# A change to a kernel

A Trainium2 kernel in raw Bass. Each change is traced through the code before it is run; then its result is given, and at the end why.

## The inputs

From the reference program:

~~~python
D_MODEL = 1024
BATCH = 1
SEQ = 256
DEPTH = 2
MIX_A = D_MODEL // 2
RET_HEADS = 4
RET_HEAD_DIM = (D_MODEL - MIX_A) // RET_HEADS
RET_WIDTH = RET_HEADS * RET_HEAD_DIM
IN_COLS = 2 * MIX_A + 4 * RET_WIDTH
CONV_WIDTH = 31
RET_CHUNK = 128
ROPE_BASE = 10000.0
S5_GROUP = 16
S5_GROUPS = D_MODEL // S5_GROUP
S5_STATE = 64
D_FF = 4 * D_MODEL
N_EVEN = (DEPTH + 1) // 2
N_ODD = DEPTH // 2
EPS = 1e-6
N_A_LAYERS = DEPTH // 2
N_B_LAYERS = DEPTH - N_A_LAYERS
SSM_EXPAND = 2
D_INNER = SSM_EXPAND * D_MODEL
SSM_HEAD_DIM = 64
SSM_HEADS = D_INNER // SSM_HEAD_DIM
SSM_GROUPS = 4
SSM_HPG = SSM_HEADS // SSM_GROUPS
D_STATE = 128
CONV_WIDTH_2 = 4
CONV_CH = D_INNER + 2 * SSM_GROUPS * D_STATE
SSM_IN = D_INNER + CONV_CH + SSM_HEADS
CHUNK = 128
ATT_HEADS = 16
KV_HEADS = 4
HEAD_DIM = 64
Q_PER_KV = ATT_HEADS // KV_HEADS
ATT_WIDTH = ATT_HEADS * HEAD_DIM
KV_WIDTH = KV_HEADS * HEAD_DIM
WINDOW = 128
BLOCK = WINDOW
ROPE_THETA = 10000.0
PLE_DIM = 256
def setup_inputs(seed=0):
    out = dict(first_inputs(seed))
    for name, value in second_inputs(seed + 1).items():
        if name != "x":
            out[name + "_2"] = value
    return out
def setup_inputs(seed=0):
    import zlib
    import numpy as np
    out = dict(_drawn_inputs(seed))
    spreads = {}
    factors = {'conv_b': 8.0,
     'cln_g': 5.84,
     'cln_b': 8.0,
     's5_lam_re': 64.0,
     'ssm_conv_b_2': 2.882,
     'kv_norm_w_2': 7.831,
     'k_norm_w_2': 8.0,
     'attn_norm_w_2': 8.0,
     'q_norm_w_2': 8.0,
     'attn_sinks_2': 64.0,
     'ple_norm_w_2': 8.0}
    for name, (base, spread) in spreads.items():
        noise = np.random.default_rng([zlib.crc32(name.encode()), seed]).standard_normal(out[name].shape)
        drawn = base * np.exp(spread * noise) if base else spread * noise
        out[name] = jnp.asarray(drawn.astype(out[name].dtype))
    for name, factor in factors.items():
        out[name] = (out[name] * factor).astype(out[name].dtype)
    return out
~~~

## The kernel

This version passes the check below. Parts that the changes do not touch are left out, as marked.

~~~python
from contextlib import ExitStack
import numpy as np
import concourse.bass as bass
from concourse import mybir
F32 = mybir.dt.float32
F32R = mybir.dt.float32r
I32 = mybir.dt.int32
ALU = mybir.AluOpType
ACT = mybir.ActivationFunctionType
AX = mybir.AxisListType
P = 128
D = 1024
DT = D // P
T = 256
# ... lines 15 to 22 left out
FT = FF // P
# ... lines 24 to 52 left out
SHIFT_M, SCALE_M, GATE_M, SHIFT_F, SCALE_F, GATE_F = range(6)
# ... lines 54 to 97 left out
STACKS = [
# ... lines 99 to 101 left out
    [("cln_g", 4), ("cln_b", 4), ("norm_f", 8), ("ssm_norm_w_2", 8), ("kv_norm_w_2", 8), ("attn_norm_w_2", 8),
     ("ple_norm_w_2", 16), ("ssm_gnorm_w_2", 16), ("c", 8), ("k_norm_w_2", 1), ("q_norm_w_2", 1)],
]
def weight_plan():
# ... lines 106 to 120 left out
    phase("ssm_out", [("ssm_out", k, n) for k in range(2) for n in range(4)])
# ... lines 122 to 126 left out
    phase("attn_out", [("attn_out", 0, n) for n in range(4)])
# ... lines 128 to 130 left out
SPLIT_LO = {"fc1_0": "vector", "glu": "vector", "fc1_1": "vector", "fc2_1": "vector", "xbc": "vector", "z": "vector",
            "ssm_out": "vector", "ple_gate_0": "vector", "q": "vector", "gate": "vector",
            "attn_out": "vector", "ple_gate_1": "vector"}
SPLIT_SETS = (("fc1_0", 8), ("glu", 4), ("fc1_1", 8), ("fc2_1", 16), ("xbc", 8), ("ssm_out", 16), ("ple_gate_0", 8), ("q", 8),
              ("attn_out", 8), ("ple_gate_1", 8))
# ... lines 136 to 150 left out
def program(nc, dram, out):
    plan, first_block = weight_plan()
# ... lines 153 to 157 left out
    with ctx:
# ... lines 159 to 166 left out
        def sem(name):
            return ctx.enter_context(nc.semaphore(name))
# ... lines 169 to 175 left out
        gains = sb("gains", [P, 4, DT])
        xT = sb("xT", [P, DT, T])
        hT = sb_both("hT", [P, DT, T])
        sq = sb_both("sq", [P, DT, T])
        rstd = sb("rstd", [P, T])
# ... lines 181 to 184 left out
        hid = big[:, :].rearrange("p (t n) -> p t n", t=FT)
# ... lines 186 to 206 left out
        def col(name, n=None):
            for s, rows in enumerate(STACKS):
                at = 0
                for row, count in rows:
                    if row == name:
                        return cols[:, s, at:at + count] if n is None else cols[:, s, at + n:at + n + 1]
                    at += count
            raise KeyError(name)
        def mod(layer, which, n=None):
# ... lines 216 to 222 stand in the diff
        s5_near = w_high_plain[:, :, :, :].rearrange("p s a b -> p s (a b)").rearrange("p s (q x) -> p s q x", q=4)
        const_here = sem("const_here")
        tables_here = sem("tables_here")
        w_high_ready = sem("w_high_ready")
        w_low_vector = sem("w_low_vector")
# ... lines 228 to 235 left out
        x_ready = sem("x_ready")
# ... lines 237 to 245 left out
        sq_ready = sem("sq_ready")
        stat_ready = sem("stat_ready")
        rstd_ready = sem("rstd_ready")
        hn_ready = sem("hn_ready")
# ... lines 250 to 337 left out
        zs_ready = sem("zs_ready")
        y_psum = sem("y_psum")
        y_skipped = sem("y_skipped")
        y_gated = sem("y_gated")
        group_sq = sem("group_sq")
        group_stat = sem("group_stat")
# ... lines 344 to 349 stand in the diff
        qk2_stat = sem("qk2_stat")
        qk2_rstd = sem("qk2_rstd")
        qk2_normed = sem("qk2_normed")
        qk2_swapped = sem("qk2_swapped")
        qk2_ready = sem("qk2_ready")
        k_both_ready = sem("k_both_ready")
# ... lines 356 to 417 left out
        h_perm = mix_flat.rearrange("p (k n) -> p k n", k=DT)
        h_rows = big[0:NCH, :].rearrange("s (g j c) -> s g j c", g=GROUPS, j=L)
        u_in = hT[:, :, :].rearrange("p a b -> p (a b)").rearrange("p (g s) -> p g s", g=GROUPS)
        state, at = carve(more, 0, 2, GROUPS, NCH)
        e_rows = [more[:, 4096 + 512 * n:4608 + 512 * n] for n in range(2)]
        turns_in = [sq[:, :, :].rearrange("p a b -> p (a b)").rearrange("p (t x) -> p t x", t=4),
# ... lines 424 to 441 left out
        ple_prod, at = carve(more, at, DT, T)
# ... lines 443 to 483 left out
        ple_gate, at = carve(ada_w_flat, at, 2, 2 * T)
# ... lines 485 to 494 left out
        ready, left, first_unit = [], [], {}
# ... lines 496 to 499 left out
        def units(phase, blocks_each, leaves):
            first_unit[phase] = len(ready)
            for n, leave in enumerate(leaves):
                ready.append(first_block.get(phase, 0) + (n + 1) * blocks_each)
                left.append(leave)
        units("w_in", 1, [(sg_ready, 1), (a_ready, 1), (sg_ready, 2), (a_ready, 2)]
              + [(qk_copied, n + 1) for n in range(4)] + [(v_ready, 1), (v_ready, 2), (g_ready, 1), (g_ready, 2)])
        units("w_out", 1, [(x_ready, n + 1) for n in range(4)])
        units("fc1_0", 1, [(hid_relu, n + 1) for n in range(16)])
        units("fc2_0", 4, [(x_ready, 4 + n + 1) for n in range(4)])
        units("s5_in", 1, [(s5_e, n + 1) for n in range(8)])
        units("s5_out", 2, [(s5_z, n + 1) for n in range(4)])
        units("glu", 1, [x for n in range(4) for x in ((glu_sig, n + 1), (glu_mul, n + 1))])
        units("fc1_1", 1, [(hid_relu, 16 + n + 1) for n in range(16)])
        units("fc2_1", 4, [(x_ready, 12 + n + 1) for n in range(4)])
        units("xbc", 1, [(xbc_copied, n + 1) for n in range(XBC_UNITS)])
        units("z", 1, [(zs_ready, n + 1) if kind == "z" else (group_rstd_ready, n + 1) for kind, n in Z_UNITS])
        for n in range(8):
            ready[first_unit["z"] + Z_UNITS.index(("z", n))] = first_block["z"] + n + 1
        units("ssm_out", 1, [(x_ready, 20 + n + 1) for n in range(4)])
        for n in range(4):
            ready[first_unit["ssm_out"] + n] += 4
        for layer, version in ((0, 7), (1, 9)):
            if layer == 1:
                units("kv", 1, [(qk2_copied, 1), (v2_ready, 1)])
                units("q", 1, [(qk2_copied, 2 + n) for n in range(4)])
                units("gate", 1, [(g2_ready, n + 1) if kind == "gate" else (o_ready, n + 1) for kind, n in ATT_UNITS])
                for n in range(4):
                    ready[first_unit["gate"] + ATT_UNITS.index(("gate", n))] = first_block["gate"] + n + 1
                units("attn_out", 1, [(x_ready, 28 + n + 1) for n in range(4)])
# ... lines 530 to 536 stand in the diff
            return PS[u % FIRST_BANKS] if u < first else PS[(u - first) % BANKS]
        def left_before(u):
            first = first_unit["s5_in"]
            if u < first:
                return left[u - FIRST_BANKS] if u >= FIRST_BANKS else None
            return left[u - BANKS] if u >= first + BANKS else None
        block = ctx.enter_context(nc.Block())
        @block.sync
        def _(sp):
            sp.dma_start(const[:, 0:FIRST], dram["const"][:, 0:FIRST]).then_inc(const_here, 16)
            sp.dma_start(cols[:, :, :], dram["cols"]).then_inc(cols_here, 16)
            sp.dma_start(xT[:, :, :], dram["x"]).then_inc(x_here, 16)
# ... lines 549 to 614 left out
        def _(act):
# ... lines 616 to 621 left out
            def round_to(end):
                while split_next[0] < len(split_order) and split_order[split_next[0]] < end:
                    c = split_next[0]
                    b = split_order[c]
                    act.wait_ge(w_here[b % RING], here[b])
                    near_read = b - first_block["glu"]
                    if near_read in (0, 1):
                        act.wait_ge(blocks_done, first_block["glu"] - 2 * (1 - near_read))
                    elif c >= 2:
                        act.wait_ge(blocks_done, split_order[c - 2] + 1)
                    for half in range(2):
                        ks = slice(4 * half, 4 * half + 4)
                        nc.scalar.activation(w_high[:, c % 2, ks], ring[:, b % RING, ks], ACT.Copy)\
                            .then_inc(w_high_ready, 1)
                    split_next[0] += 1
            def round_tiles(dst, src, bias=None):
                if bias is None:
                    ins = nc.scalar.activation(rounded(dst), src, ACT.Copy)
                else:
                    ins = nc.scalar.activation(rounded(dst), src, ACT.Identity, bias=bias, scale=1.0)
                ins.then_inc(a_high, 1)
            def round_normed(count):
                for k in range(DT):
                    act.wait_ge(hn_ready, count + k + 1)
                    round_tiles(sq[:, k], hT[:, k])
            def unit(phase, n):
                u = first_unit[phase] + n
                round_to(ready[u] + 1)
                act.wait_ge(blocks_done, ready[u])
                return pair(bank_of(u))
# ... lines 652 to 654 left out
            nc.scalar.activation(c_spread[:, :, PIECES - 1], col("c"), ACT.Silu).then_inc(c_ready, 1)
            def log_and_exp():
                nc.scalar.preload_act_table_set("natural_log_exp_and_others")
            normed_before = (0, 8, 16, 24, 32, 32, 40, 48, 64)
            def norm_squares(i, version):
                log_and_exp()
                for p in range(4):
                    if version == 0:
                        act.wait_ge(x_here, 16)
                    else:
                        act.wait_ge(x_ready, 4 * (version - 1) + p + 1)
                    if p == 0 and i > 0:
                        act.wait_ge(stat_ready, i)
                    nc.scalar.activation(squares(i)[:, 2 * p:2 * p + 2], xT[:, 2 * p:2 * p + 2], ACT.Square)\
                        .then_inc(sq_ready, 1)
            def norm_rstd(i):
                act.wait_ge(stat_ready, i + 1)
                if i > 0:
                    act.wait_ge(hn_ready, normed_before[i])
                link(nc.scalar.activation(lnv[:, :], STAT[:, 0:T], ACT.Ln, bias=eps, scale=1.0 / D))
                nc.scalar.activation(rstd[:, :], lnv[:, :], ACT.Exp, scale=-0.5).then_inc(rstd_ready, 1)
            def norm_stats(i, version):
                norm_squares(i, version)
                norm_rstd(i)
            def shift(i, layer, which):
                for k in range(DT):
                    act.wait_ge(hn_ready, 8 * i + k + 1)
                    dst, src = hT[:, k], hT[:, k]
# ... lines 683 to 685 left out
                    nc.scalar.activation(dst, src, ACT.Identity, bias=mod(layer, which, k), scale=1.0)\
# ... lines 687 to 695 left out
            norm_stats(0, 0)
# ... lines 697 to 699 left out
            for j in range(2):
                ps = unit("w_in", 2 * j)
                if j:
                    act.wait_ge(a_ready, 1)
                nc.scalar.activation(sgate, ps, ACT.Sigmoid).then_inc(sg_ready, 1)
                modulation_row(PIECES + 2 * j)
                modulation_row(PIECES + 2 * j + 1)
            for j in range(4):
                ps = unit("w_in", 4 + j)
# ... lines 709 to 712 left out
            for j in range(2):
                ps = unit("w_in", 8 + j)
                nc.scalar.activation(vnat[:, :, NB * j:NB * j + NB], ps, ACT.Copy).then_inc(v_ready, 1)
                modulation_row(PIECES + 8 + j)
            for j in range(2):
                ps = unit("w_in", 10 + j)
                nc.scalar.activation(gsilu[:, 2 * j:2 * j + 2], ps, ACT.Silu).then_inc(g_ready, 1)
                modulation_row(PIECES + 10 + j)
            log_and_exp()
            for h in range(HEADS):
                act.wait_ge(ret_psum, h + 1)
                nc.scalar.activation(ret[:, h], MISC[2][:, 0:T], ACT.Copy)
                nc.scalar.activation(ret_sq[:, h % 2], MISC[2][:, 0:T], ACT.Square).then_inc(ret_copied, 1)
# ... lines 726 to 736 left out
            nc.scalar.activation(sq[:, 0:MT], conv, ACT.Square).then_inc(cen_sq, 1)
            act.wait_ge(ln_psum, 2)
            link(nc.scalar.activation(lnv[:, :], STAT[:, 0:T], ACT.Ln, bias=eps, scale=1.0 / MIX))
            nc.scalar.activation(rstd[:, :], lnv[:, :], ACT.Exp, scale=-0.5).then_inc(ln_rstd, 1)
            act.wait_ge(s5_args, 1)
            nc.scalar.activation(s5_mag, s5_a, ACT.Exp).then_inc(s5_fun, 1)
            for k in range(MT):
                act.wait_ge(ln_scaled, k + 1)
                nc.scalar.activation(mixT[:, k], conv[:, k], ACT.Silu, bias=col("cln_b", k), scale=1.0)\
# ... lines 746 to 749 left out
            def relu_unit(phase, n):
                nc.scalar.activation(hid[:, 2 * n:2 * n + 2], unit(phase, n), ACT.Relu).then_inc(hid_relu, 1)
            def square_unit(n):
                act.wait_ge(hid_relu, n + 1)
                a = hid[:, 2 * n:2 * n + 2]
                nc.scalar.activation(a, a, ACT.Square).then_inc(hid_ready, 1)
# ... lines 756 to 772 left out
            for p in range(4):
                modulation_row(24 + p)
                if p == 2:
                    round_to(first_block["fc1_0"] + 2)
            norm_stats(1, 1)
            for k in range(DT):
                act.wait_ge(hn_ready, 8 * 1 + k + 1)
                round_tiles(sq[:, k], hT[:, k], mod(0, SHIFT_F, k))
# ... lines 781 to 808 left out
            nc.scalar.activation(shrink[:, :, 1:NCH], s5_a.unsqueeze(2).to_broadcast([P, GROUPS, NCH - 1]), ACT.Exp,
# ... lines 810 to 812 left out
            norm_stats(2, 2)
# ... lines 814 to 821 left out
            def copy_e(n):
                act.wait_ge(blocks_done, ready[first_unit["s5_in"] + n])
# ... lines 824 to 827 left out
            for n in range(8):
                if n < 7:
                    copy_e(n + 1)
                ps = bank_of(first_unit["s5_in"] + n)
# ... lines 832 to 836 left out
            def copy_states(n):
                act.wait_ge(turned_out, n + 1)
                if n >= 2:
                    act.wait_ge(blocks_done, ready[first_unit["s5_out"] + n - 2])
# ... lines 841 to 845 left out
            def gelu(n):
                act.wait_ge(blocks_done, ready[first_unit["s5_out"] + n])
                dst = z_cols[:, n // 2, :, 64 * (n % 2):64 * (n % 2) + 64].rearrange("p j (a c) -> p a j c", c=GC)
                src = bank_of(first_unit["s5_out"] + n)[:, :].rearrange("p (a j c) -> p a j c", a=4, j=L)
                nc.scalar.activation(dst, src, ACT.Gelu_apprx_tanh).then_inc(s5_z, 1)
            def round_z(half):
                for n in (2 * half, 2 * half + 1):
                    act.wait_ge(z_ready, 2 * half + 2)
                    round_tiles(sq[:, 2 * n:2 * n + 2], mixT[:, 2 * n:2 * n + 2])
# ... lines 855 to 861 left out
            round_to(first_block["glu"] + 1)
# ... lines 863 to 867 left out
            for n in range(4):
                ps = unit("glu", 2 * n)
                if n:
                    act.wait_ge(glu_mul, n)
                nc.scalar.activation(glu_gate, ps, ACT.Sigmoid).then_inc(glu_sig, 1)
            round_to(first_block["fc1_1"] + 1)
            norm_stats(3, 3)
            for k in range(DT):
                act.wait_ge(hn_ready, 8 * 3 + k + 1)
                round_tiles(sq[:, k], hT[:, k], mod(1, SHIFT_F, k))
            for n in range(17):
                if n < 16:
                    relu_unit("fc1_1", n)
                if n >= 1:
                    act.wait_ge(hid_ready, 16 + n)
                    round_tiles(hid_high[:, 2 * n - 2:2 * n], hid[:, 2 * n - 2:2 * n])
            round_to(first_block["xbc"] + 1)
            act.wait_ge(small_here, 16)
            nc.scalar.activation(rounded(dt_w_high), dt_w, ACT.Copy).then_inc(dt_w_rounded, 1)
            norm_stats(4, 4)
# ... lines 888 to 890 left out
            norm_stats(5, 5)
            round_normed(32)
            act.wait_ge(pad_zero, 1)
            for m in range(XBC_UNITS):
                ps = unit("xbc", m)
# ... lines 896 to 900 left out
                for i in range(2):
                    tile = 16 + 2 * m + i if m < 4 else 2 * (m - 4) + i
                    ins = nc.scalar.activation(convolved[:, m % 2, T * i:T * i + T], ps[:, i], ACT.Copy,
                                               scale=col("ssm_conv_w_2", 72 + tile))
# ... lines 905 to 910 left out
                def silu(m):
                    act.wait_ge(xbc_conv, m + 1)
                    for i in range(2):
                        tile = 16 + 2 * m + i if m < 4 else 2 * (m - 4) + i
                        dst = bc_tiles[:, 2 * m + i] if m < 4 else xs[:, tile]
                        ins = nc.scalar.activation(dst, convolved[:, m % 2, T * i:T * i + T], ACT.Silu,
                                                   bias=col("ssm_conv_b_2", tile), scale=1.0)
# ... lines 918 to 921 left out
            log_and_exp()
# ... lines 923 to 925 left out
            def group_squared(g):
# ... lines 927 to 929 left out
                nc.scalar.activation(group_squares[:, 4 * (g % 2):4 * (g % 2) + 4], xs[:, 4 * g:4 * g + 4], ACT.Square)\
                    .then_inc(group_sq, 1)
            def group_root(g):
# ... lines 933 to 935 left out
                ps = bank_of(first_unit["z"] + Z_UNITS.index(("group", g)))
# ... lines 937 to 939 left out
            def round_group(g):
                for t in range(4 * g, 4 * g + 4):
                    act.wait_ge(y_ready, t + 1)
                    round_tiles(y_high[:, t], xs[:, t])
            decays(0)
            decays(1)
            for n in range(8):
                ps = unit("z", Z_UNITS.index(("z", n)))
                nc.scalar.activation(zs[:, 2 * n:2 * n + 2], ps, ACT.Silu).then_inc(zs_ready, 1)
                log_and_exp()
# ... lines 950 to 954 left out
                if n == 6:
                    round_to(first_block["ssm_out"] + 1)
# ... lines 957 to 960 left out
            round_to(first_block["ssm_out"] + 2)
            group_squared(3)
            group_root(2)
            round_to(first_block["ssm_out"] + 3)
            round_group(2)
# ... lines 966 to 986 stand in the diff
            def head_norm(m):
                ps = unit("kv", 0) if m == 0 else unit("q", m - 1)
                if m >= 2:
                    act.wait_ge(qk2_stat, m - 1)
                nc.scalar.activation(head_sq2[:, 2 * (m % 2):2 * (m % 2) + 2], ps, ACT.Square)
                nc.scalar.activation(qk2[:, 2 * m:2 * m + 2], ps, ACT.Copy).then_inc(qk2_copied, 1)
                if m == 0:
                    ps = unit("kv", 1)
# ... lines 995 to 1026 left out
            def round_output(t):
                act.wait_ge(o_ready, t + 1)
                round_tiles(att_high[:, t], mixT[:, t])
            def gate_silu(n):
                nc.scalar.activation(g2[:, 2 * n:2 * n + 2], unit("gate", ATT_UNITS.index(("gate", n))), ACT.Silu)\
                    .then_inc(g2_ready, 1)
                log_and_exp()
# ... lines 1034 to 1037 left out
                    gate_silu((t + 1) // 2)
                if t + 1 < ATT_TILES:
                    exponents(t + 1)
                copy_turned(t)
                if t >= 2:
                    round_output(t - 2)
# ... lines 1044 to 1050 stand in the diff
                                     ACT.Copy).then_inc(out_copied, 1)
        @block.tensor
        def _(pe):
            def start_unit(phase, n):
                u = first_unit[phase] + n
                if left_before(u):
# ... lines 1057 to 1091 left out
            def project(phase, n, x, arrived=None, unit=None):
                ps = pair(start_unit(phase, n if unit is None else unit))
# ... lines 1094 to 1114 left out
            def swept(phase, n, unit=None):
                b = first_block[phase] + n
                ps = pair(start_unit(phase, n if unit is None else unit))
                high, low = w_high[:, split_place[b] % 2], rounded(ring[:, b % RING])
                x_high, x_low = rounded(sq[:, :, :]), rounded(hT[:, :, :])
# ... lines 1120 to 1165 left out
                if n < ADA_PIECES:
                    turn, slot = divmod(n - PIECES, ADA_SLOTS)
                    pe.wait_ge(ada_here[slot], 16 * (turn + 1))
                    last = partial_rows(piece, ada_slots[slot])
                last.then_inc(ada_parts, 1)
# ... lines 1171 to 1177 stand in the diff
                for k in range(DT):
                    if k % 2 == 0:
# ... lines 1180 to 1186 stand in the diff
            pe.wait_ge(c_ready, 1)
            for n in range(PIECES):
                pe.wait_ge(ada0_here[n // 2], 32)
                w = (big, more)[n // 4][:, 2048 * (n % 4):2048 * (n % 4) + 2048]
                last = partial_rows(n, w.rearrange("p (k n) -> p k n", k=KB))
# ... lines 1192 to 1197 left out
            for n in range(8):
                project("w_in", n, (hT,), h_arrived(0) if n == 0 else None)
                modulation(PIECES + n)
            for n in range(8, 10):
                project_tokens("w_in", n, hT)
                modulation(PIECES + n)
            for n in range(10, 12):
                project("w_in", n, (hT,))
                modulation(PIECES + n)
            pe.wait_ge(mods_ready, 1)
            pe.wait_ge(rstd_ready, 1)
# ... lines 1209 to 1244 left out
            for k in range(MT):
                last = nc.tensor.matmul(STAT[:, 0:T], ones, sq[:, k], start=(k == 0), stop=(k == MT - 1))
# ... lines 1247 to 1255 left out
            norm_stats(1)
# ... lines 1257 to 1288 left out
            for n in range(16):
                if n == 0:
                    swept("fc1_0", 0)
                else:
                    project("fc1_0", n, (sq, hT))
# ... lines 1294 to 1308 left out
            for n in range(4):
                project_deep("fc2_0", n, 4, (hid,), lambda k: pe.wait_ge(hid_ready, k // 2 + 1) if k % 2 == 0 else None,
                             after_block)
            norm_stats(2)
# ... lines 1313 to 1402 left out
            for n in range(8):
                project("glu", n, (sq, mixT), split_arrived("glu", 2) if n == 0 else None)
            norm_stats(3)
            for n in range(16):
                if n == 0:
                    swept("fc1_1", 0)
                else:
                    project("fc1_1", n, (sq, hT))
            for n in range(4):
                project_deep("fc2_1", n, 4, (hid_high, hid), split_arrived("fc2_1", 2))
            norm_stats(4)
            norm_stats(5)
# ... lines 1415 to 1422 left out
            def spread(t):
                if t >= 2:
                    pe.wait_ge(seg_ready, t - 1)
                for h in range(2):
                    one_hot = ident[0:SSM_HEADS, 2 * t + h:2 * t + h + 1].to_broadcast([SSM_HEADS, P])
# ... lines 1428 to 1450 left out
            for m in range(XBC_UNITS):
                if m == 0:
                    swept("xbc", 0)
                else:
                    project("xbc", m, (sq, hT))
                if m == 0:
                    pe.wait_ge(small_here, 16)
                    pe.wait_ge(dt_w_low, 1)
                    for i in range(TT):
                        for k in range(KB):
                            for n, (x, w) in enumerate(((sq, dt_w_high), (hT, dt_w_high), (sq, dt_w))):
# ... lines 1462 to 1490 left out
            for n in range(8):
                project("z", n, (sq, hT), unit=Z_UNITS.index(("z", n)))
# ... lines 1493 to 1503 left out
            for kb in range(2):
                for n in range(4):
                    if kb == 0:
                        banks.append(pair(start_unit("ssm_out", n)))
                    arrived = split_arrived("ssm_out") if n == 0 else None
                    block_products("ssm_out", 4 * kb + n, (lambda k: arrived(KB * kb + k)) if arrived else None,
# ... lines 1510 to 1514 left out
            def embedding(layer, norm):
                w = start_block(f"ple_proj_{layer}", 0).rearrange("p a b -> p (a b)").rearrange(
                    "p (k n) -> p k n", k=PLE // P)
                pe.wait_ge(p_here, 16)
                for n in range(4):
                    ps = pair(start_unit(f"ple_proj_{layer}", n))
                    for i in range(2):
                        for k in range(PLE // P):
# ... lines 1523 to 1532 stand in the diff
            norm_stats(7)
            def head_stats(m):
                pe.wait_ge(qk2_copied, m + 1)
                if m >= 2:
                    pe.wait_ge(qk2_rstd, m - 1)
# ... lines 1538 to 1574 left out
            project("kv", 0, (mixT,), lambda k: pe.wait_ge(hn_ready, 48 + k + 1))
            project_tokens("kv", 1, mixT)
            head_stats(0)
            for n in range(4):
                if n == 0:
                    swept("q", 0)
                else:
                    project("q", n, (sq, hT))
# ... lines 1583 to 1585 left out
            def gate(n):
                project("gate", n, (sq, hT), unit=ATT_UNITS.index(("gate", n)))
# ... lines 1588 to 1598 left out
            for n in range(4):
                project("attn_out", n, (att_high, mixT), split_arrived("attn_out") if n == 0 else None)
            embedding(1, 8)
            for n in range(4):
                ps = pair(start_unit("final", n))
                pe.wait_ge(x_ready, 4 * 8 + n + 1)
                for t in range(TT):
                    for i in range(2):
                        last = nc.tensor.transpose(ps[:, t, P * i:P * i + P], xT[:, 2 * n + i, P * t:P * t + P], ident)
                last.then_inc(x_psum, 1)
        @block.vector
        def _(dve):
# ... lines 1611 to 1620 left out
            def lower_to(end):
                while split_next[0] < len(split_order) and split_order[split_next[0]] < end:
                    c = split_next[0]
                    b = split_order[c]
                    for half in range(2):
                        dve.wait_ge(w_high_ready, 2 * c + half + 1)
                        ks = slice(4 * half, 4 * half + 4)
                        w = ring[:, b % RING, ks]
                        nc.vector.tensor_tensor(rounded(w), w, w_high[:, c % 2, ks], ALU.subtract)\
                            .then_inc(w_low_vector, 1)
                    split_next[0] += 1
            def lower_tiles(name, n, full, high):
                dve.wait_ge(a_high, SET_BASE[name] + n + 1)
                nc.vector.tensor_tensor(rounded(full), full, rounded(high), ALU.subtract).then_inc(a_low, 1)
            def unit(phase, n):
                u = first_unit[phase] + n
                lower_to(ready[u] + 1)
                dve.wait_ge(blocks_done, ready[u])
                return pair(bank_of(u))
            dve.wait_ge(const_here, 16)
            dve.wait_ge(cols_here, 16)
            def modulation(g):
# ... lines 1643 to 1649 left out
                nc.vector.tensor_tensor(mods[:, g * n:g * n + n], src, col("ada_b")[:, g * n:g * n + n],
                                        ALU.add).then_inc(mods_ready, 1)
            def gain(i):
                layer, which = i // 2, (SCALE_M, SCALE_F)[i % 2]
                dve.wait_ge(mods_ready, 3 * layer + (1, 3)[i % 2])
                link(nc.vector.scalar_tensor_tensor(out=gains[:, i], in0=mod(layer, which), scalar=1.0,
                                                    in1=col("norm_g")[:, 8 * i:8 * i + 8], op0=ALU.add, op1=ALU.mult))
            def normed(i, gain_col):
                dve.wait_ge(rstd_ready, i + 1)
                for k in range(DT):
                    nc.vector.scalar_tensor_tensor(out=hT[:, k], in0=xT[:, k], scalar=gain_col(k), in1=rstd[:, :],
                                                   op0=ALU.mult, op1=ALU.mult).then_inc(hn_ready, 1)
            def residual(phase, gate, first=0, last=4):
                for n in range(first, last):
                    ps = unit(phase, n)
                    for i in range(2):
                        k = 2 * n + i
                        ins = nc.vector.scalar_tensor_tensor(out=xT[:, k], in0=ps[:, i], scalar=gate(k), in1=xT[:, k],
                                                             op0=ALU.mult, op1=ALU.add)
                    ins.then_inc(x_ready, 1)
# ... lines 1670 to 1674 left out
            for j in range(2):
                dve.wait_ge(sg_ready, j + 1)
                ps = unit("w_in", 2 * j + 1)
                nc.vector.tensor_tensor(apad[:, 2 * j:2 * j + 2, PAD:PAD + T], ps, sgate, ALU.mult).then_inc(a_ready, 1)
            dve.wait_ge(a_ready, 2)
            def taps(first, last):
                for tap in range(first, last):
                    for k in range(MT):
                        w = col("conv_w", 4 * tap + k)
                        if tap == 0:
                            step(nc.vector.tensor_scalar(conv[:, k], apad[:, k, 0:T], w, col("conv_b", k),
# ... lines 1686 to 1695 left out
            def rotate(j):
                dve.wait_ge(qk_copied, j + 1)
                a, b = qk[:, 2 * j:2 * j + 2], qk_swap[:, 2 * j:2 * j + 2]
                nc.vector.tensor_tensor(a, a, table("rope_cos").unsqueeze(1).to_broadcast([P, 2, T]), ALU.mult)
                link(nc.vector.tensor_tensor(b, b, table("rope_sin").unsqueeze(1).to_broadcast([P, 2, T]), ALU.mult))
# ... lines 1701 to 1728 left out
            nc.vector.tensor_tensor(conv, conv, mean.to_broadcast([P, MT, T]), ALU.subtract).then_inc(centred, 1)
# ... lines 1730 to 1736 left out
            def lower_next():
                lower_to(split_order[split_next[0]] + 1)
# ... lines 1739 to 1791 left out
            def s5_inputs_scaled(between):
                dve.wait_ge(braw_here, 16)
                shape = [P, GROUPS, GC]
                f = tuple(x.unsqueeze(2).to_broadcast(shape) for x in (s5_fr, s5_fi))
# ... lines 1796 to 1864 left out
            dve.wait_ge(rstd_ready, 2)
            for k in range(DT):
                nc.vector.scalar_tensor_tensor(out=hT[:, k], in0=xT[:, k], scalar=gains[:, 1, k:k + 1],
                                               in1=rstd[:, :], op0=ALU.mult, op1=ALU.mult).then_inc(hn_ready, 1)
            for k in range(DT):
                dve.wait_ge(a_high, SET_BASE["fc1_0"] + k + 1)
                nc.vector.scalar_tensor_tensor(out=rounded(hT[:, k]), in0=hT[:, k], scalar=mod(0, SHIFT_F, k),
                                               in1=rounded(sq[:, k]), op0=ALU.add, op1=ALU.subtract).then_inc(a_low, 1)
# ... lines 1873 to 1968 left out
            lower_to(first_block["glu"] + 1)
            for n in range(2):
                lower_tiles("glu", n, mixT[:, 2 * n:2 * n + 2], sq[:, 2 * n:2 * n + 2])
            dve.wait_ge(z_psum, 3)
            nc.vector.tensor_copy(z_tiles(1, 0), z_turned(0)).then_inc(z_ready, 1)
            for n in range(2, 4):
                lower_tiles("glu", n, mixT[:, 2 * n:2 * n + 2], sq[:, 2 * n:2 * n + 2])
            for n in range(4):
                lower_to(first_block["glu"] + 2 * n + 2)
                dve.wait_ge(glu_sig, n + 1)
                ps = unit("glu", 2 * n + 1)
                if n >= 1:
                    dve.wait_ge(x_ready, 8 + n)
                tt(glu_prod, ps, glu_gate, ALU.mult).then_inc(glu_mul, 1)
                dve.wait_ge(glu_mul, n + 1)
                for i in range(2):
                    k = 2 * n + i
                    ins = nc.vector.scalar_tensor_tensor(out=xT[:, k], in0=glu_prod[:, i], scalar=mod(1, GATE_M, k),
                                                         in1=xT[:, k], op0=ALU.mult, op1=ALU.add)
                ins.then_inc(x_ready, 1)
            dve.wait_ge(rstd_ready, 4)
            for k in range(DT):
                nc.vector.scalar_tensor_tensor(out=hT[:, k], in0=xT[:, k], scalar=gains[:, 3, k:k + 1],
                                               in1=rstd[:, :], op0=ALU.mult, op1=ALU.mult).then_inc(hn_ready, 1)
            for k in range(DT):
                dve.wait_ge(a_high, SET_BASE["fc1_1"] + k + 1)
                nc.vector.scalar_tensor_tensor(out=rounded(hT[:, k]), in0=hT[:, k], scalar=mod(1, SHIFT_F, k),
                                               in1=rounded(sq[:, k]), op0=ALU.add, op1=ALU.subtract).then_inc(a_low, 1)
            def square_unit(base, n):
                dve.wait_ge(hid_relu, base + n + 1)
                a = hid[:, 2 * n:2 * n + 2]
                nc.vector.tensor_tensor(a, a, a, ALU.mult).then_inc(hid_ready, 1)
            for n in range(17):
                if n < 16:
                    lower_to(first_block["fc1_1"] + n + 2)
                    square_unit(16, n)
                if n >= 1:
                    lower_tiles("fc2_1", n - 1, hid[:, 2 * n - 2:2 * n], hid_high[:, 2 * n - 2:2 * n])
# ... lines 2007 to 2012 left out
            dve.wait_ge(rstd_ready, 5)
            for k in range(DT):
                ins = nc.vector.scalar_tensor_tensor(out=xT[:, k], in0=xT[:, k], scalar=col("norm_f", k), in1=rstd[:, :],
                                                     op0=ALU.mult, op1=ALU.mult)
                if k % 2:
                    ins.then_inc(x_ready, 1)
# ... lines 2019 to 2022 left out
            def plain_norm(i, name, dst, first=0):
                dve.wait_ge(rstd_ready, i + 1)
                for k in range(DT):
                    nc.vector.scalar_tensor_tensor(out=dst[:, k], in0=xT[:, k], scalar=col(name, first + k),
                                                   in1=rstd[:, :], op0=ALU.mult, op1=ALU.mult).then_inc(hn_ready, 1)
            def split_norm(i, name, phase, first=0, before_low=None):
                dve.wait_ge(rstd_ready, i + 1)
                for k in range(DT):
                    nc.vector.scalar_tensor_tensor(out=hT[:, k], in0=xT[:, k], scalar=col(name, first + k),
                                                   in1=rstd[:, :], op0=ALU.mult, op1=ALU.mult).then_inc(hn_ready, 1)
                for k in range(DT):
                    lower_tiles(phase, k, hT[:, k], sq[:, k])
# ... lines 2035 to 2037 left out
            lower_to(first_block["xbc"] + 1)
            split_norm(5, "ssm_norm_w_2", "xbc")
            def convolve(m):
                dve.wait_ge(xbc_copied, m + 1)
                src = padded[:, m % 4].rearrange("p (k n) -> p k n", k=2)
                for tap in range(3):
                    for i in range(2):
                        tile = 16 + 2 * m + i if m < 4 else 2 * (m - 4) + i
                        w = col("ssm_conv_w_2", 24 * tap + tile)
# ... lines 2047 to 2072 left out
            def weigh_by_dt(n):
                dve.wait_ge(xt_psum, n + 1)
                ps = (STAT, MISC[2])[n % 2][:, :].rearrange("p (k t h c) -> p k t h c", k=2, t=TT, h=2)
                for i in range(2):
                    tile = 2 * n + i
                    ins = nc.vector.tensor_tensor(
                        xdt[:, :, P * tile:P * tile + P].rearrange("p t (h c) -> p t h c", h=2), ps[:, i],
                        dt_y[:, :, 2 * tile:2 * tile + 2].unsqueeze(3).to_broadcast([P, TT, 2, SSM_DIM]), ALU.mult)
# ... lines 2081 to 2091 left out
            lower_to(first_block["xbc"] + 2)
            for m in range(XBC_UNITS):
                if m == 0:
# ... lines 2095 to 2097 left out
                    link(nc.vector.tensor_tensor(dt_y, ps, dt_bias.unsqueeze(1).to_broadcast([P, TT, SSM_HEADS]), ALU.add))
                    link(nc.vector.tensor_scalar(dt_p, dt_y, -1.0, None, ALU.mult))
                    nc.vector.tensor_tensor(dt_s, dt_y, dt_p, ALU.max).then_inc(dt_args, 1)
                lower_to(first_block["xbc"] + m + 2)
                convolve(m)
                if m == 0:
                    lower_to(first_block["xbc"] + 3)
# ... lines 2105 to 2117 left out
            def group_normed(g):
                dve.wait_ge(group_rstd_ready, g + 1)
                for t in range(4 * g, 4 * g + 4):
                    nc.vector.scalar_tensor_tensor(out=xs[:, t], in0=xs[:, t], scalar=col("ssm_gnorm_w_2", t),
                                                   in1=group_rstd[:, g % 2], op0=ALU.mult, op1=ALU.mult)\
                        .then_inc(y_ready, 1)
            def weigh(t):
                dve.wait_ge(seg_exp, t + 1)
                s = seg[:, t % 2]
                nc.vector.tensor_tensor(s, s, cb[:, t // 4].unsqueeze(1).to_broadcast([P, 2, SEG]), ALU.mult)\
# ... lines 2128 to 2130 left out
            lower_to(first_block["z"] + 1)
# ... lines 2132 to 2136 left out
            def lower_group(g):
                for t in range(4 * g, 4 * g + 4):
                    lower_tiles("ssm_out", t, xs[:, t], y_high[:, t])
            for n in range(8):
                lower_to(first_block["z"] + n + 2)
# ... lines 2142 to 2159 left out
                if n == 5:
                    lower_group(0)
            lower_to(first_block["ssm_out"] + 2)
            group_normed(2)
            lower_to(first_block["ssm_out"] + 3)
            lower_group(2)
# ... lines 2166 to 2189 stand in the diff
            def head_normed(m):
                dve.wait_ge(qk2_rstd, m + 1)
                for i in range(2):
                    a = qk2[:, 2 * m + i]
                    ins = nc.vector.scalar_tensor_tensor(out=a, in0=a, scalar=col("q_norm_w_2" if m else "k_norm_w_2", 0),
                                                         in1=head_rstd2[:, m % 2, T * i:T * i + T], op0=ALU.mult,
                                                         op1=ALU.mult)
                ins.then_inc(qk2_normed, 1)
            def rotate2(m):
                dve.wait_ge(qk2_swapped, m + 1)
                a, b = qk2[:, 2 * m:2 * m + 2], swap2[:, m % 2].rearrange("p (k n) -> p k n", k=2)
                nc.vector.tensor_tensor(a, a, rope_cos.unsqueeze(1).to_broadcast([P, 2, T]), ALU.mult)
                link(nc.vector.tensor_tensor(b, b, rope_sin.unsqueeze(1).to_broadcast([P, 2, T]), ALU.mult))
                nc.vector.tensor_tensor(a, a, b, ALU.add).then_inc(qk2_ready, 1)
            def masked(t):
# ... lines 2205 to 2217 left out
                sink = sinks[:, 2 * t:2 * t + 2].unsqueeze(2).to_broadcast([P, 2, 2])
# ... lines 2219 to 2233 left out
            def gated_output(t):
                dve.wait_ge(o_psum, t + 1)
                dve.wait_ge(g2_ready, t // 2 + 1)
                nc.vector.tensor_tensor(mixT[:, t],
                                        bank_of(first_unit["gate"] + ATT_UNITS.index(("out", t)))[:, 0:T], g2[:, t], ALU.mult).then_inc(o_ready, 1)
            for m in range(5):
                lower_to(first_block["q"] + m + 1)
# ... lines 2241 to 2246 left out
            lower_to(first_block["gate"] + 2)
            for t in range(ATT_TILES):
                if t in (1, 3):
                    lower_to(first_block["gate"] + (t + 1) // 2 + 2)
# ... lines 2251 to 2254 left out
                    rotate2(4)
                if t >= 1:
                    gated_output(t - 1)
                if t >= 4:
                    lower_tiles("attn_out", t - 4, mixT[:, t - 4], att_high[:, t - 4])
            lower_to(first_block["attn_out"] + 1)
# ... lines 2261 to 2268 stand in the diff
    "w_fc2", "norm_f", "p_2", "positions_2", "ssm_norm_w_2", "ssm_in_w_2", "ssm_conv_w_2", "ssm_conv_b_2",
    "ssm_dt_bias_2", "ssm_a_log_2", "ssm_d_2", "ssm_gnorm_w_2", "ssm_out_w_2", "kv_norm_w_2", "kv_w_2",
    "k_norm_w_2", "attn_norm_w_2", "attn_in_w_2", "q_norm_w_2", "attn_sinks_2", "attn_out_w_2", "ple_norm_w_2",
    "ple_gate_w_2", "ple_proj_w_2",
]
def weights_by_name(inputs):
    w = {"w_in": inputs["w_in"][0], "w_out": inputs["w_out"][0], "glu_a": inputs["w_glu_a"][0][Z_ORDER],
         "glu_b": inputs["w_glu_b"][0][Z_ORDER], "ssm_in": inputs["ssm_in_w_2"][0], "ssm_out": inputs["ssm_out_w_2"][0],
         "kv": inputs["kv_w_2"], "attn_in": inputs["attn_in_w_2"][0], "attn_out": inputs["attn_out_w_2"][0]}
    for layer in range(2):
        w[f"fc1_{layer}"], w[f"fc2_{layer}"] = inputs["w_fc1"][layer], inputs["w_fc2"][layer]
        w[f"ple_gate_{layer}"], w[f"ple_proj_{layer}"] = inputs["ple_gate_w_2"][layer], inputs["ple_proj_w_2"][layer]
# ... lines 2281 to 2283 left out
def laid_out_inputs(inputs):
# ... lines 2285 to 2311 left out
    return {
# ... lines 2313 to 2317 left out
        "x": by_partition(x["x"][0].T).reshape(P, DT, T),
# ... lines 2319 to 2342 left out
~~~

## The check

Each version is built for the chip and then run in the instruction-level simulator with its race detector on. The run must end, and the outputs must be finite and agree with the reference within bounds. A version can fail by a data race, a semaphore race, a deadlock, NaN or inf, wrong values, a read of memory that it has not written, or a refusal by the build. The simulator fills memory that was never written with NaN and refuses most reads of bytes that still belong to an earlier tile. The race detector takes semaphore waits and drains, with what follows from them, as order. Queue order serves between TensorE's matmuls and transposes, except in the row-tile case below; on another engine it does not order a compute instruction's write after an earlier compute instruction's read, whatever the distance. It also counts as data races, when nothing orders them, two engines on one PSUM bank and 32-partition quadrant, reads included; two matmuls from different row tiles of one tiling mode into one bank and quadrant; and two Pool instructions in which different Q7 cores both read or both write the same 16 partitions, the cores being counted from each operand's start partition. A wait on an engine's compute instruction covers its earlier compute instructions. Most reads of SBUF or PSUM bytes last written under another tensor's name are refused, padding included.

## Change 1, to the kernel above

~~~diff
--- before.py
+++ after.py
@@ -216,7 +216,7 @@
             at = layer * 48 + which * 8
             return mods[:, at:at + 8] if n is None else mods[:, at + n:at + n + 1]
         def squares(i):
-            return hid[:, 0:DT] if i in (3, 7) else sq
+            return hid[:, 0:DT] if i in (3, 6, 7, 8) else sq
         def rounded(x):
             return bass.AP(tensor=twins[x.tensor.name], offset=x.offset, ap=x.ap)
         w_high = rounded(w_high_plain[:, :, :, :])
@@ -344,6 +344,7 @@
         group_rstd_ready = sem("group_rstd_ready")
         y_ready = sem("y_ready")
         pp_ready = sem("pp_ready")
+        ple_scaled = sem("ple_scaled")
         ple_sig = sem("ple_sig")
         ple_mul = sem("ple_mul")
         qk2_copied = sem("qk2_copied")
@@ -530,7 +531,7 @@
             units(f"ple_proj_{layer}", 0, [(pp_ready, 4 * layer + n + 1) for n in range(4)])
             for n in range(4):
                 ready[first_unit[f"ple_proj_{layer}"] + n] = first_block[f"ple_proj_{layer}"] + 1
-            units(f"ple_gate_{layer}", 1, [(ple_sig, 4 * layer + n + 1) for n in range(4)])
+            units(f"ple_gate_{layer}", 1, [(ple_scaled, 4 * layer + n + 1) for n in range(4)])
         units("final", 0, [(out_copied, n + 1) for n in range(4)])
         def bank_of(u):
             first = first_unit["s5_in"]
@@ -966,21 +967,30 @@
             group_root(3)
             round_to(first_block["ssm_out"] + 4)
             round_group(3)
-            def embedding(layer, norm, version):
+            def embedding(layer, norm, version, phase):
+                log_and_exp()
+                for n in range(4):
+                    round_to(ready[first_unit[phase] + n] + 1 if n < 3 else first_block[f"ple_gate_{layer}"] + 1)
+                    act.wait_ge(x_ready, 4 * (version - 1) + n + 1)
+                    for k in (2 * n, 2 * n + 1):
+                        act.wait_ge(hn_ready, normed_before[norm] + k + 1)
+                        round_tiles(sq[:, k], hT[:, k])
+                    if n == 0:
+                        act.wait_ge(stat_ready, norm)
+                    nc.scalar.activation(squares(norm)[:, 2 * n:2 * n + 2], xT[:, 2 * n:2 * n + 2], ACT.Square)\
+                        .then_inc(sq_ready, 1)
                 round_to(first_block[f"ple_gate_{layer}"] + 1)
-                norm_squares(norm, version)
                 for n in range(4):
                     ps = unit(f"ple_proj_{layer}", n)
                     nc.scalar.activation(ple_prod[:, 2 * n:2 * n + 2], ps, ACT.Copy).then_inc(pp_ready, 1)
+                round_to(first_block[f"ple_gate_{layer}"] + 2)
                 norm_rstd(norm)
-                round_normed(normed_before[norm])
                 for n in range(4):
-                    ps = unit(f"ple_gate_{layer}", n)
-                    if n >= 2:
-                        act.wait_ge(ple_mul, 4 * layer + n - 1)
-                    nc.scalar.activation(ple_gate[:, n % 2].rearrange("p (k n) -> p k n", k=2), ps, ACT.Sigmoid)\
-                        .then_inc(ple_sig, 1)
-            embedding(0, 6, 6)
+                    round_to(first_block[f"ple_gate_{layer}"] + min(n + 3, 4))
+                    act.wait_ge(ple_scaled, 4 * layer + n + 1)
+                    g = ple_gate[:, n % 2]
+                    nc.scalar.activation(g, g, ACT.Sigmoid).then_inc(ple_sig, 1)
+            embedding(0, 6, 6, "ssm_out")
             round_to(first_block["q"] + 1)
             norm_stats(7, 7)
             round_normed(56)
@@ -1044,7 +1054,7 @@
             round_to(first_block["attn_out"] + 2)
             round_output(ATT_TILES - 2)
             round_output(ATT_TILES - 1)
-            embedding(1, 8, 8)
+            embedding(1, 8, 8, "attn_out")
             for n in range(4):
                 act.wait_ge(x_psum, n + 1)
                 nc.scalar.activation(out_rows[:, :, NB * n:NB * n + NB], pair(bank_of(first_unit["final"] + n)),
@@ -1171,7 +1181,7 @@
             def idle_products(i, count):
                 for _ in range(count):
                     nc.tensor.matmul(MISC[2 if i == 5 else 0][:, 0:T], ident, const[:, 0:T], start=True, stop=True)
-            def norm_stats(i):
+            def norm_stats(i, idle=True):
                 if i > 0:
                     pe.wait_ge(rstd_ready, i)
                 idle_products(i, {1: 4, 5: 5, 7: 8}.get(i, 0))
@@ -1180,7 +1190,7 @@
                         pe.wait_ge(sq_ready, 4 * i + k // 2 + 1)
                     last = nc.tensor.matmul(STAT[:, 0:T], ones, squares(i)[:, k], start=(k == 0), stop=(k == DT - 1))
                 last.then_inc(stat_ready, 1)
-                if i > 0:
+                if i > 0 and idle:
                     idle_products(i, 5)
             pe.wait_ge(const_here, 16)
             norm_stats(0)
@@ -1523,10 +1533,10 @@
                             last = nc.tensor.matmul(ps[:, i], w[:, k, P * (2 * n + i):P * (2 * n + i) + P],
                                                     p_tiles[:, 2 * layer + k], start=(k == 0), stop=(k == PLE // P - 1))
                 last.then_inc(blocks_done, 1)
-                norm_stats(norm)
                 for n in range(4):
                     if n == 0:
                         swept(f"ple_gate_{layer}", 0)
+                        norm_stats(norm, idle=False)
                     else:
                         project(f"ple_gate_{layer}", n, (sq, hT))
             embedding(0, 6)
@@ -2166,24 +2176,37 @@
             group_normed(3)
             lower_to(first_block["ssm_out"] + 4)
             lower_group(3)
-            def add_projection(phase):
+            def embedding(layer, norm, phase, version):
                 for n in range(4):
+                    if n == 3:
+                        lower_to(first_block[f"ple_gate_{layer}"] + 1)
+                    if n == 3:
+                        lower_to(first_block[f"ple_gate_{layer}"] + 1)
                     nc.vector.tensor_tensor(xT[:, 2 * n:2 * n + 2], xT[:, 2 * n:2 * n + 2], unit(phase, n), ALU.add)\
                         .then_inc(x_ready, 1)
-            add_projection("ssm_out")
-            def embedding(layer, norm):
-                lower_to(first_block[f"ple_gate_{layer}"] + 1)
-                split_norm(norm, "ple_norm_w_2", f"ple_gate_{layer}", 8 * layer)
+                    dve.wait_ge(x_ready, 4 * (version - 1) + n + 1)
+                    for k in (2 * n, 2 * n + 1):
+                        nc.vector.tensor_scalar(hT[:, k], xT[:, k], col("ple_norm_w_2", 8 * layer + k), None, ALU.mult)\
+                            .then_inc(hn_ready, 1)
+                    for k in (2 * n - 2, 2 * n - 1) if n else ():
+                        lower_tiles(f"ple_gate_{layer}", k, hT[:, k], sq[:, k])
+                for k in (6, 7):
+                    lower_tiles(f"ple_gate_{layer}", k, hT[:, k], sq[:, k])
+                lower_to(first_block[f"ple_gate_{layer}"] + 2)
+                dve.wait_ge(rstd_ready, norm + 1)
                 for n in range(4):
-                    lower_to(first_block[f"ple_gate_{layer}"] + min(n + 2, 4))
+                    g = ple_gate[:, n % 2].rearrange("p (k n) -> p k n", k=2)
+                    if n >= 2:
+                        dve.wait_ge(ple_mul, 4 * layer + n - 1)
+                    nc.vector.tensor_tensor(g, unit(f"ple_gate_{layer}", n), rstd[:, :].unsqueeze(1).to_broadcast([P, 2, T]),
+                                            ALU.mult).then_inc(ple_scaled, 1)
                     dve.wait_ge(ple_sig, 4 * layer + n + 1)
-                    g = ple_gate[:, n % 2].rearrange("p (k n) -> p k n", k=2)
                     a = ple_prod[:, 2 * n:2 * n + 2]
                     nc.vector.tensor_tensor(a, a, g, ALU.mult).then_inc(ple_mul, 1)
                     dve.wait_ge(ple_mul, 4 * layer + n + 1)
                     nc.vector.tensor_tensor(xT[:, 2 * n:2 * n + 2], xT[:, 2 * n:2 * n + 2], a, ALU.add)\
                         .then_inc(x_ready, 1)
-            embedding(0, 6)
+            embedding(0, 6, "ssm_out", 6)
             lower_to(first_block["q"] + 1)
             plain_norm(7, "kv_norm_w_2", mixT)
             split_norm(7, "attn_norm_w_2", "q")
@@ -2261,8 +2284,7 @@
             gated_output(ATT_TILES - 1)
             for t in range(4, ATT_TILES):
                 lower_tiles("attn_out", t, mixT[:, t], att_high[:, t])
-            add_projection("attn_out")
-            embedding(1, 8)
+            embedding(1, 8, "attn_out", 8)
 INPUTS = [
     "x", "c", "norm_g", "ada_w", "ada_b", "w_in", "conv_w", "conv_b", "cln_g", "cln_b", "w_out", "s5_lam_re",
     "s5_lam_im", "s5_log_step", "s5_b_re", "s5_b_im", "s5_c_re", "s5_c_im", "s5_d", "w_glu_a", "w_glu_b", "w_fc1",
~~~

### Trace

**Step 1. The hunks in order.**
1. `squares(i)`: norms 6 and 8 put their squares in `hid[:, 0:DT]` (in `big`, 2048 columns) instead of `sq`.
2. A new semaphore, `ple_scaled`.
3. The `ple_gate` bank release becomes `(ple_scaled, 4 * layer + n + 1)`.
4. ScalarE `embedding`: rounding of `hT` into `sq` and the squares interleave with the projection. `norm_rstd` moves after the `ple_prod` copies. Sigmoid runs in place on `ple_gate`.
5. The call for layer 1.
6. and 7. PE `norm_stats` takes `idle`.
8. `norm_stats(norm, idle=False)` moves behind `swept`.
9. VectorE `embedding`: residual add, unnormalised `hT`, lowering, then `ple_scaled`, `ple_mul` and the final add.
10. The call for layer 1.

**Step 2. Is the arithmetic the same?** The old form was `hT = xT * w * rstd`, then matmul, then sigmoid. `rstd` is one value per token, constant over the contracted feature axis. It therefore factors out: `unit(...) * rstd` with `rstd[:, :].unsqueeze(1).to_broadcast([P, 2, T])` gives the same pre-activation. The output layout is features on partitions and tokens along the free axis, matching `rstd` as [P, T]. The values agree apart from rounding.

**Step 3. Counts of `hn_ready` and `x_ready`.** `normed_before[6]` is 40. Norm 6 raises it with eight `tensor_scalar` increments to 48, and norm 7 adds 16 to reach 64 = `normed_before[8]`. ScalarE waits 40+k+1, then 64+k+1. Version 6 gives `x_ready` 21..24 and version 8 gives 29..32, which match the `left` lists `20 + n + 1` and `28 + n + 1`. `sq_ready` still receives four increments per norm. These counts hold.

**Step 4. Do block rounding and lowering deadlock in layer 0?** Let F be the first block of `ssm_out`. From PE's order, `ple_proj` is F+8 and `ple_gate` is F+9..F+12; `ready` for ssm_out unit n is F+5+n.
- Trip n=0: ScalarE does `round_to(F+6)`, rounding F+4 and F+5. F+5 waits `blocks_done` ≥ F+4. VectorE's `unit` lowers through F+5, then waits F+5 done. It adds, raises `x_ready` to 21, and writes `hT[0]` and `hT[1]`. ScalarE then rounds those tiles.
- Trip n=2: ScalarE rounds F+7 before its `x_ready` wait. VectorE lowers F+7, and its `lower_tiles` for k=2,3 needs only ScalarE's trip 1.
- Trip n=3: ScalarE rounds F+9, needing F+7 blocks done, and only afterwards waits `x_ready` 24. VectorE's `lower_to(F+10)` waits for that rounding, which depends on nothing VectorE has yet to do. The doubled `if n == 3` is a no-op the second time.

No cycle appears. The ring depth and DMA waits are left out, but every wanted block is at most a few ahead of the finished ones.

**Step 5. The gate part.** ScalarE copies `ple_prod`, does `round_to(F+11)` needing F+8 done, then waits `stat_ready` 7. PE reaches that after `swept`, which needs F+9 lowered and all tiles lowered; VectorE does both before waiting `rstd_ready` 7. Does PE's bank for gate unit 0 wait on something later? It waits on an older unit, at the latest a `pp_ready`, which ScalarE raises before `norm_rstd`.

At gate n=0, VectorE lowers F+10 and raises `ple_scaled` to 1. ScalarE rounds F+11 first, needing F+10 blocks done (the swept block). At n=1, VectorE lowers F+11, and ScalarE rounds F+12 needing F+11 done. At n=3, `lower_to(F+14)` would reach only `kv`, which is not in `SPLIT_LO`. Everything moves forward.

**Step 6. Layer 1.** With G the first block of `attn_out`, ready is G+n+1. ScalarE has rounded through G+1, then takes G+2 at n=1, G+3 at n=2, and gate block G+5 at n=3 (needs G+3 done). VectorE asks for G+2 in unit 1; ScalarE's trip 0 needs only `x_ready` 29, hn 65 and 66, and an old `stat_ready` 8. This mirrors layer 0 and does not lock.

**Step 7. `ple_gate` buffers.** VectorE writes `g`, ScalarE overwrites it after `ple_scaled`, and VectorE reads after `ple_sig`. Slot reuse at n=2 follows `dve.wait_ge(ple_mul, 4 * layer + n - 1)`, which is n=0's product. At layer 1, n=0, VectorE has already waited `ple_mul` 4. Since VectorE's write itself follows the product, ScalarE's dropped `ple_mul` wait is not needed.

**Step 8. `rstd` and `STAT`.** The new reader of `rstd` is the scaling op. Norm 7's rewrite waits `hn_ready` 48, which no longer covers that read. ScalarE's earlier `act.wait_ge(ple_scaled, 4 * layer + n + 1)` at n=3 does cover it. PE's next STAT write waits `rstd_ready` 7, so ScalarE has read norm 6's sum.

**Step 9. `sq`, `hT`, `xT`.** ScalarE writes `sq` after `x_ready` 21, which follows F+5 blocks; PE's z matmuls precede those, and PE completes in order. VectorE's new `hT` write has the same `blocks_done` wait. `lower_tiles` in place waits `a_high`, raised after ScalarE read `hT`. The final write to `xT` follows VectorE's earlier `tensor_scalar` reads: ScalarE waited on `hn_ready` and VectorE then waited `a_high`, so the reads are complete. ScalarE's squares of `xT` precede `stat_ready`, then `rstd_ready`, which VectorE awaits.

**Step 10. Squares in `hid`.** They start once unit 0 is added, while PE still runs units 1..3, reading `xs` and `y_high`, or `att_high` and `mixT`. An overlap with the first 2048 columns of `big` would race. The lines placing `xs`, `y_high` and `att_high` are left out, so this stays unsettled. Reuse between norms is ordered by `act.wait_ge(stat_ready, norm)`. The matmul reads `squares(i)` under the plain name ScalarE wrote.

**Step 11. Legality, banks and tables.** The scaling op has one PSUM input and one SBUF input; the Trainium skill's PSUM page allows at most one tensor input from PSUM on VectorE. Release by `ple_scaled` marks VectorE's read, the only reader now, so PE's next write to that bank is ordered. Dropping idle matmuls removes only `MISC` writes. `log_and_exp` precedes Copy, Square, Ln and Exp; Sigmoid comes last, and norm 7 preloads again.

**Step 12. Weighing.** Every wait traced is met and every printed hazard has an order. The riskiest new access is the write to `hid[:, 0:DT]` under the running projection; its reuse by norms is closed by the `stat_ready` wait, but its neighbours in `big` are unseen. The forecast is a pass, with a data race there as the main alternative.

Verdict before the run: it passes the check (chance of passing: 70 in 100).

### Result

The version passed the check. It also gave the right result on a Trainium2 chip.

## Why change 1 passed

A near version deadlocked:

~~~text
DeadlockException: Deadlock detected!
simulate(): machine quiescent with 25 timeline(s) still parked — deadlock:
  core 0 I-12394: parked on SemWait { wait: SyncWait { sync_type: semaphore, id: 102, ant_name: Some("w_high_ready"), wait_mode: sem_ge_imm, wait_value: Some(161), wait_reg: None }, receive_overhead_ns: 7 }
  core 0 I-1727: parked on SemWait { wait: SyncWait { sync_type: semaphore, id: 118, ant_name: Some("x_ready"), wait_mode: sem_ge_imm, wait_value: Some(21), wait_reg: None }, receive_overhead_ns: 4 }
[cut]
~~~

From that version to this one:

~~~diff
--- before.py
+++ after.py
@@ -968,9 +968,8 @@
             round_to(first_block["ssm_out"] + 4)
             round_group(3)
-            def embedding(layer, norm, version):
+            def embedding(layer, norm, version, phase):
                 log_and_exp()
                 for n in range(4):
-                    if n == 3:
-                        round_to(first_block[f"ple_gate_{layer}"] + 1)
+                    round_to(ready[first_unit[phase] + n] + 1 if n < 3 else first_block[f"ple_gate_{layer}"] + 1)
                     act.wait_ge(x_ready, 4 * (version - 1) + n + 1)
                     for k in (2 * n, 2 * n + 1):
@@ -981,4 +980,5 @@
                     nc.scalar.activation(squares(norm)[:, 2 * n:2 * n + 2], xT[:, 2 * n:2 * n + 2], ACT.Square)\
                         .then_inc(sq_ready, 1)
+                round_to(first_block[f"ple_gate_{layer}"] + 1)
                 for n in range(4):
                     ps = unit(f"ple_proj_{layer}", n)
@@ -991,5 +991,5 @@
                     g = ple_gate[:, n % 2]
                     nc.scalar.activation(g, g, ACT.Sigmoid).then_inc(ple_sig, 1)
-            embedding(0, 6, 6)
+            embedding(0, 6, 6, "ssm_out")
             round_to(first_block["q"] + 1)
             norm_stats(7, 7)
@@ -1055,5 +1055,5 @@
             round_output(ATT_TILES - 2)
             round_output(ATT_TILES - 1)
-            embedding(1, 8, 8)
+            embedding(1, 8, 8, "attn_out")
             for n in range(4):
                 act.wait_ge(x_psum, n + 1)
@@ -2179,4 +2179,8 @@
             def embedding(layer, norm, phase, version):
                 for n in range(4):
+                    if n == 3:
+                        lower_to(first_block[f"ple_gate_{layer}"] + 1)
+                    if n == 3:
+                        lower_to(first_block[f"ple_gate_{layer}"] + 1)
                     nc.vector.tensor_tensor(xT[:, 2 * n:2 * n + 2], xT[:, 2 * n:2 * n + 2], unit(phase, n), ALU.add)\
                         .then_inc(x_ready, 1)
~~~

The tightest spot is the mutual wait between ScalarE and VectorE in `embedding`. Let F be the first `ssm_out` block. Before it, ScalarE's `round_to(first_block["ssm_out"] + 4)` stops after F+3. VectorE's `unit(phase, 0)` runs `lower_to(ready[u] + 1)` with ready at F+5, so it needs F+4 and F+5 rounded before it adds and raises `x_ready` to 21.

The near version waited `x_ready` first and rounded only at `n == 3`. Its message shows both ends: `w_high_ready` 161 and `x_ready` 21. In `lower_to`, 161 is `2 * c + half + 1` with c = 80 and half 0. That c is likely F+4: the earlier split phases come to 76 blocks if `xbc` has 12, a count not printed. The message gives no engine names. In the printed lines only VectorE waits on `w_high_ready`; `x_ready` 21 is waited for on ScalarE and also on VectorE and, as a bank release, on TensorE, but VectorE's wait comes after its own increment to 21 and TensorE's, at `ple_proj` unit 0, after all `ssm_out` blocks, of which F+4 is not yet lowered, so the parked one is ScalarE's.

The passing line, `round_to(ready[first_unit[phase] + n] + 1 if n < 3 else ...)`, uses the same bound as VectorE's `unit` and stands before `act.wait_ge(x_ready, ...)`. On trip 0 it rounds F+4 and F+5 and needs at most `blocks_done` F+4, which needs no `x_ready` 21. At n = 3 it rounds the first gate block ahead of `x_ready` 24. The rule comes from the code's waits: an engine must issue what its partner needs before parking on the partner's result.

The trace in hindsight. The forecast was right, and Step 4 decided it: it rounds F+4 and F+5 before the `x_ready` wait, which is what the near run shows to matter.

One false detail stands in Step 5, "At gate n=0, VectorE lowers F+10". `lower_to(first_block[f"ple_gate_{layer}"] + 2)` lowers F+10 before the `rstd_ready` wait, so `unit` finds nothing left at n=0. Step 1 is also wrong that `norm_rstd` moves after the `ple_prod` copies: it already stood after them in the old code. The verdict is unaffected.

Step 10 rested on left-out lines. The clean simulator run settles, for the race detector, whether `hid[:, 0:DT]` overlaps live operands in an unordered way; the chip run gave the right result. Step 4 left the ring and DMA waits open; the run ended without a deadlock.

To carry over. When two engines' loops are interleaved so that one waits on the other's result, check that each trip issues the blocks its partner's helper demands, to the same bound, before that wait.
